# A change to a kernel

A Trainium2 kernel in Tile for eight cores. Each change is traced through the code before it is run; then its result is given, and at the end why.

## The inputs

From the reference program:

~~~python
D_MODEL = 1024
BATCH = 1
SEQ = 1024
DEPTH = 1
M_HEADS = 4
M_QK = 128
M_V = 256
M_CHUNK = 128
A_HEADS = 8
A_DH = 64
A_DV = 2 * A_DH
Q_BLOCK = 128
ROPE_THETA = 10000.0
D_FF = 2816
CONV_W = 3
EPS = 1e-6
M_QK_W = M_HEADS * M_QK
M_V_W = M_HEADS * M_V
N_GATE = 4 * M_HEADS
A_QK_W = A_HEADS * 2 * A_DH
A_V_W = A_HEADS * A_DV
SPLITS = (M_QK_W, M_QK_W, M_V_W, M_V_W, N_GATE, A_QK_W, A_QK_W, A_V_W, D_MODEL, D_MODEL)
D_IN = sum(SPLITS)
kernel_name = "hybrid_mlstm_diffattn_convffn_encoder"
_first_inputs = setup_float32
_narrow_inputs = setup_float32
~~~

The reference program's inputs, by name, type and shape, before any split over the cores:

~~~text
x: bfloat16 [1, 1024, 1024]
norm1: bfloat16 [1, 1024]
w_in: bfloat16 [1, 1024, 8208]
gate_bias: bfloat16 [1, 16]
m_out_norm: bfloat16 [1, 1024]
q_norm: bfloat16 [1, 64]
k_norm: bfloat16 [1, 64]
lam_q1: bfloat16 [1, 64]
lam_k1: bfloat16 [1, 64]
lam_q2: bfloat16 [1, 64]
lam_k2: bfloat16 [1, 64]
a_out_norm: bfloat16 [1, 128]
p_a: bfloat16 [1, 1024, 1024]
p_b: bfloat16 [1, 1024, 1024]
w_o: bfloat16 [1, 1024, 1024]
norm2: bfloat16 [1, 1024]
w_up: bfloat16 [1, 1024, 5632]
conv_w: bfloat16 [1, 3, 1, 5632]
conv_b: bfloat16 [1, 5632]
w_down: bfloat16 [1, 2816, 1024]
~~~

## The kernel

This version passes the check below.

~~~python
import math
import ml_dtypes
import numpy as np
import concourse.bass as bass
from concourse import mybir
from concourse.libnrt import (
    PhysicalAddress,
    get_dma_mask_from_physical,
    logical_to_physical_core_id,
)
from concourse.kernels.custom_comms.mesh import (
    tile_mesh_allgather_device,
    tile_mesh_alltoall_device,
)
BF = mybir.dt.bfloat16
F16 = mybir.dt.float16
F32 = mybir.dt.float32
I32 = mybir.dt.int32
AF = mybir.ActivationFunctionType
ALU = mybir.AluOpType
AX = mybir.AxisListType
G8 = [list(range(8))]
EPS = 1e-6
LAM0 = 0.8 - 0.6 * math.exp(-0.3 * 0)
NODE = 128
def _plan(slot):
    phys = [logical_to_physical_core_id(lg, slot, trn_type="TRN2") for lg in range(NODE)]
    res = {}
    for lg in range(NODE):
        first = lg - lg % 8
        masks = [get_dma_mask_from_physical(phys[first + r], phys[first]) for r in range(8)]
        total = sum(bin(m).count("1") for m in masks)
        res[phys[lg]] = (lg % 8, phys[first], masks[lg % 8], total)
    return [res[p] for p in range(NODE)]
def input_shard_spec():
    return {}
def _consts():
    ident = np.eye(128, dtype=np.float32)
    s = np.arange(128)[:, None]
    l = np.arange(128)[None, :]
    mask = np.concatenate([np.where(s <= l, 0.0, -1e30), np.where(s >= l, 0.0, -1e30)], axis=1)
    sel = np.zeros((128, 8, 128), np.float32)
    for c in range(8):
        for b in (0, 32, 64):
            sel[b + c, c, :] = 1.0
    com = np.concatenate([ident, mask, sel.reshape(128, 1024)], axis=1).astype(ml_dtypes.bfloat16)
    cpc = np.zeros((8, 128, 14), np.float32)
    for p in range(8):
        cpc[p, :, p // 2] = 1.0
        cpc[p, :, 4 + 2 * (p // 2)] = 1.0
        cpc[p, :, 5 + 2 * (p // 2)] = 1.0
        cpc[p, :, 12] = 0.0 if p == 0 else 1.0
        cpc[p, :, 13] = 0.0 if p == 7 else 1.0
    pos = np.arange(1024, dtype=np.float32)
    inv = (np.float32(10000.0) ** (-np.arange(0, 64, 2, dtype=np.float32) / np.float32(64))).astype(np.float32)
    ang = pos[:, None] * inv[None, :]
    cs = np.concatenate([np.cos(ang), np.sin(ang)], axis=1).astype(np.float32)
    return ident, com, cpc, cs
def kernel(tc, ins, outs):
    nc = tc.nc
    V, S, P, T = nc.vector, nc.scalar, nc.gpsimd, nc.tensor
    sy = nc.sync
    id_np, com_np, cpc_np, cs_np = _consts()
    id_d = nc.inline_tensor(id_np, name="k_id")
    com_d = nc.inline_tensor(com_np, name="k_com")
    cpc_d = nc.inline_tensor(cpc_np.reshape(8 * 128, 14), name="k_cpc")
    cs_d = nc.inline_tensor(cs_np, name="k_cs")
    x = ins["x"][0]
    w_in = ins["w_in"][0]
    out = outs[0][0]
    pid = sy.partition_id()
    p128 = pid * 128
    h128 = (pid // 2) * 128
    def rsqrt(pool, xin, n, tag, iters=2):
        p = xin.shape[0]
        ii = pool.tile([p, n], I32, name=tag + "_i")
        y = pool.tile([p, n], F32, name=tag + "_y")
        a = pool.tile([p, n], F32, name=tag + "_a")
        V.tensor_scalar(ii[:], xin.bitcast(I32), 1, None, ALU.logical_shift_right)
        V.tensor_scalar(y[:].bitcast(I32), ii[:], -1.0, 1597463007.0, ALU.mult, ALU.add)
        for _ in range(iters):
            V.tensor_tensor(a[:], y[:], y[:], ALU.mult)
            V.scalar_tensor_tensor(a[:], a[:], -0.5, xin, ALU.mult, ALU.mult)
            V.scalar_tensor_tensor(y[:], a[:], 1.5, y[:], ALU.add, ALU.mult)
        return y
    def kp(ap):
        return ap.rearrange("(k p) c -> p k c", p=128)
    KB = 1024
    nbytes = lambda sh, dt: -(-int(np.prod(sh[1:])) * (2 if dt in (BF, F16) else 4) // 32) * 32
    with tc.sbuf_pool(name="cst", bufs=1) as C, \
         tc.sbuf_pool(name="sml", bufs=1) as A, \
         tc.sbuf_pool(name="rot", bufs=2) as R, \
         tc.sbuf_pool(name="big", bufs=1, reuse_waits="tile") as M, \
         tc.psum_pool(name="psM", bufs=3, reuse_waits="tile") as PM, \
         tc.psum_pool(name="psC", bufs=1, reuse_waits="tile") as PC, \
         tc.psum_pool(name="psT", bufs=2, reuse_waits="tile") as PT, \
         tc.psum_pool(name="ps1", bufs=2, reuse_waits="tile") as P1:
        class Region:
            def __init__(self, lo):
                self.o = lo
            def __call__(self, shape, dt, name):
                t = M.tile(shape, dt, name=name, offset=self.o)
                self.o += nbytes(shape, dt)
                return t
        at = lambda off, shape, dt, name: M.tile(shape, dt, name=name, offset=off)
        O_PA, O_PB, O_WO, O_G0, O_G1 = 0, 16 * KB, 32 * KB, 48 * KB, 66 * KB
        O_G2 = 84 * KB + 512
        O_ML = O_G2 + 18 * KB + 512
        O_AT = O_ML + 38 * KB + 640 + 32
        O_TM = O_AT + 34 * KB + 128
        comb = C.tile([128, 384], BF, name="comb")
        identf_t = C.tile([128, 128], F32, name="identf")
        cpc = C.tile([128, 14], F32, name="cpc")
        identh = C.tile([128, 128], F16, name="identh")
        onesb = C.tile([128, 128], BF, name="onesb")
        n12 = C.tile([128, 17], F32, name="n12")
        vt = C.tile([128, 4, 44], F32, name="vt")
        xTo = C.tile([128, 8, 130], BF, name="xTo")
        hTa = C.tile([128, 8, 130], BF, name="hTa")
        hTb = C.tile([128, 8, 130], BF, name="hTb")
        tg = C.tile([128, 8, 260], BF, name="tg")
        identf = identf_t[:]
        identb = comb[:, 0:128]
        maskn = comb[:, 128:384]
        vb = A.tile([128, 528], BF, name="vb")
        nraw = A.tile([17, 128], BF, name="nraw")
        pm = lambda shape=(128, 512), dt=F32: PM.tile(list(shape), dt, name="pm")
        p1_ = lambda shape=(128, 512), dt=F32: P1.tile(list(shape), dt, name="p1")
        pc_ = lambda shape=(128, 512), dt=F32: PC.tile(list(shape), dt, name="pc")
        pt_ = lambda shape=(128, 512), dt=F32: PT.tile(list(shape), dt, name="pt")
        xr = at(O_PA, [128, 8, 1024], BF, "xr")
        xnT = at(O_G1, [128, 8, 1024], F16, "xnT")
        rw = Region(O_G2)
        Wm = rw([128, 8, 16], BF, "Wm")
        Wa = rw([128, 8, 512], BF, "Wa")
        Wb = rw([128, 8, 384], BF, "Wb")
        Wg = rw([128, 8, 256], BF, "Wg")
        ml = Region(O_ML)
        qkv = ml([128, 8, 385], BF, "qkv")
        o_qT = ml.o
        qT = ml([128, 1024], BF, "qT")
        kT = ml([128, 1024], BF, "kT")
        ml.o += 32
        ha = at(o_qT, [128, 8, 128], BF, "ha")
        sba = at(o_qT + 2 * KB, [128, 8, 130], BF, "sba")
        mog = ml([128, 8, 128], BF, "mog")
        Cb = ml([128, 2, 8, 129], BF, "Cb")
        o_hh = ml.o
        kw = ml([128, 2, 8, 128], BF, "kw")
        hh = at(o_hh, [128, 8, 128], F32, "hh")
        o_gr = ml.o
        gr = ml([8, 4, 128], F32, "gr")
        t1, t2, bb, ee, MM, mu = [ml([8, 2, 128], F32, n) for n in ("t1", "t2", "bb", "ee", "MM", "mu")]
        o_rows = ml.o
        rows = ml([8, 4, 2, 128], F32, "rows")
        spr = [ml([8, 2, 128], F32, f"spr{i}") for i in range(3)]
        NM, ES, IW = [ml([72, 2, 128], BF, n) for n in ("NM", "ES", "IW")]
        selb = ml([72, 8, 128], BF, "selb")
        assert ml.o <= O_AT, ml.o
        ra = Region(O_AT)
        o_pT0 = ra.o
        Ct = ra([128, 8, 2, 64], F16, "Ct")
        St = ra([128, 8, 2, 64], F16, "St")
        qkr = ra([128, 8, 256], F16, "qkr")
        o_cs = ra.o
        cs = ra([128, 8, 64], F32, "cs")
        sbb = ra([128, 8, 130], BF, "sbb")
        o_pT1 = ra.o
        rA = ra([128, 16, 2, 64], F16, "rA")
        rB = ra([128, 16, 2, 64], F16, "rB")
        va = ra([128, 8, 130], F16, "va")
        qTc = [ra([128, 1024], F16, f"qTc{i}") for i in range(2)]
        kTc = [ra([128, 1024], F16, f"kTc{i}") for i in range(2)]
        oo = ra([128, 8, 128], F32, "oo")
        assert ra.o <= O_TM, (ra.o, O_TM)
        tgt = at(O_PB, [128, 8, 256], BF, "tgt")
        sbg = at(O_TM, [128, 8, 260], BF, "sbg")
        def xload(c):
            sy.dma_start(out=xr[:, c, :], in_=x[c * 128:(c + 1) * 128, :])
        def wload(dst, col):
            sy.dma_start(out=dst, in_=kp(w_in[:, bass.ds(col, 128)]))
        def bload(o, n, ap):
            sy.dma_start(out=vb[:, o:o + n], in_=ap.unsqueeze(0).to_broadcast([128, n]))
        sy.dma_start(out=comb[:], in_=com_d[:, 0:384])
        xload(0)
        sy.dma_start(out=nraw[0:8, :], in_=ins["norm1"][0].rearrange("(j p) -> j p", p=128))
        sy.dma_start(out=nraw[8:16, :], in_=ins["norm2"][0].rearrange("(j p) -> j p", p=128))
        sy.dma_start(out=nraw[16:17, :], in_=ins["a_out_norm"][0].unsqueeze(0))
        for c in range(1, 8):
            xload(c)
        sy.dma_start(out=Wm[:], in_=kp(w_in[:, 3072:3088]))
        for i in range(3):
            wload(Wb[:, :, i * 128:(i + 1) * 128], p128 + 3088 + 1024 * i)
        wload(Wa[:, :, 0:128], h128)
        wload(Wa[:, :, 128:256], h128 + 512)
        wload(Wa[:, :, 256:384], p128 + 1024)
        wload(Wa[:, :, 384:512], p128 + 2048)
        bload(0, 16, ins["gate_bias"][0])
        sy.dma_start(out=cpc[:], in_=cpc_d[bass.ds(p128, 128), :])
        sy.dma_start(out=identf_t[:], in_=id_d[:, :])
        sy.dma_start(out=cs[:], in_=cs_d[:, :].rearrange("(c p) f -> p c f", p=128))
        bload(16, 128, ins["m_out_norm"][0, bass.ds(p128, 128)])
        sy.dma_start(out=selb[:], in_=com_d[0:72, 384:1408].rearrange("p (c l) -> p c l", c=8))
        bload(144, 64, ins["q_norm"][0])
        bload(208, 64, ins["k_norm"][0])
        for i, nm in enumerate(("lam_q1", "lam_k1", "lam_q2", "lam_k2")):
            bload(272 + 64 * i, 64, ins[nm][0])
        wload(Wg[:, :, 0:128], p128 + 6160)
        wload(Wg[:, :, 128:256], p128 + 7184)
        wup = ins["w_up"][0]
        wdn = ins["w_down"][0]
        groups = [(g * 3, min(3, 22 - g * 3)) for g in range(8)]
        G = {}
        def gload(g, off):
            b0, n = groups[g]
            wua = at(off, [128, 8, 2, n * 128], BF, f"wua{g}")
            wd = at(off + n * 4 * KB, [128, n, 1024], BF, f"wd{g}")
            ld = sy.dma_start(out=wua[:, :, 1, :], in_=kp(wup[:, 2816 + b0 * 128:2816 + (b0 + n) * 128]))
            sy.dma_start(out=wua[:, :, 0, :], in_=kp(wup[:, b0 * 128:(b0 + n) * 128]))
            sy.dma_start(out=wd[:], in_=wdn[b0 * 128:(b0 + n) * 128, :].rearrange("(k p) c -> p k c", p=128))
            G[g] = (wua, wd)
            return ld
        V.tensor_copy(identh[:], identb)
        V.memset(onesb[:], 1.0)
        pn = pm((128, 1024), BF)
        T.transpose(pn[:, 0:17], nraw[:], identb[0:17, 0:17])
        V.tensor_copy(n12[:], pn[:, 0:17])
        anT = C.tile([128, 1], F32, name="anT")
        V.tensor_scalar(anT[:], n12[:, 16:17], 1.0 - LAM0, None, ALU.mult)
        ss = A.tile([128, 8], F32, name="ss")
        px = [f((128, 1024), BF) for f in (pm, pt_, pm, pt_, pm, p1_, pc_, p1_)]
        for c in range(8):
            jk = at(O_AT + (c % 2) * 2 * KB, [128, 1024], BF, f"jx{c}")
            if c in (1, 3, 5):
                V.tensor_tensor_reduce(out=jk[:], in0=xr[:, c, :], in1=xr[:, c, :], scale=1.0, scalar=0.0,
                                       op0=ALU.mult, op1=ALU.add, accum_out=ss[:, c:c + 1])
            else:
                S.activation(jk[:], xr[:, c, :], AF.Square, accum_out=ss[:, c:c + 1])
            for j in range(8):
                T.transpose(px[j][:, c * 128:(c + 1) * 128], xr[:, c, j * 128:(j + 1) * 128], identb)
        for j in range(8):
            if j in (2, 5, 7):
                S.activation(xnT[:, j, :], px[j][:], AF.Copy, scale=n12[:, j:j + 1])
            else:
                V.tensor_scalar(xnT[:, j, :], px[j][:], n12[:, j:j + 1], None, ALU.mult)
        V.tensor_scalar(ss[:], ss[:], 1.0 / 1024, EPS, ALU.mult, ALU.add)
        rx = rsqrt(A, ss[:], 8, "rx")
        rxh = A.tile([128, 8], F32, name="rxh")
        V.tensor_scalar(rxh[:], rx[:], 0.5, None, ALU.mult)
        wo = at(O_WO, [128, 8, 1024], BF, "wo")
        pa = at(O_PA, [128, 8, 1024], BF, "pa")
        pb = at(O_PB, [128, 8, 1024], BF, "pb")
        gload(0, O_G0)
        sy.dma_start(out=wo[:], in_=kp(ins["w_o"][0]))
        sy.dma_start(out=pa[:], in_=kp(ins["p_a"][0]))
        def xc(k, c):
            return xnT[:, k, c * 128:(c + 1) * 128]
        def attn_tables():
            for qk in range(2):
                g = A.tile([128, 64], F32, name=f"g{qk}")
                P.tensor_scalar(g[:], vb[:, 144 + 64 * qk:208 + 64 * qk], 0.125 if qk == 0 else 1.0, None, ALU.mult)
                ng = A.tile([128, 32], F32, name=f"ng{qk}")
                P.tensor_scalar(ng[:], g[:, 32:64], -1.0, None, ALU.mult)
                b8 = lambda ap: ap.unsqueeze(1).to_broadcast([128, 8, 32])
                P.tensor_tensor(Ct[:, :, qk, 0:32], cs[:, :, 0:32], b8(g[:, 0:32]), ALU.mult)
                P.tensor_tensor(Ct[:, :, qk, 32:64], cs[:, :, 0:32], b8(g[:, 32:64]), ALU.mult)
                P.tensor_tensor(St[:, :, qk, 0:32], cs[:, :, 32:64], b8(ng[:]), ALU.mult)
                P.tensor_tensor(St[:, :, qk, 32:64], cs[:, :, 32:64], b8(g[:, 0:32]), ALU.mult)
        pmg = pc_()
        for c in range(8):
            for k in range(8):
                T.matmul(pmg[:, c * 16:(c + 1) * 16], lhsT=xc(k, c), rhs=Wm[:, k, :], start=(k == 0), stop=(k == 7))
        gt = A.tile([128, 8, 16], F32, name="gt")
        V.tensor_tensor(gt[:], pmg[:, 0:128].rearrange("p (c g) -> p c g", c=8),
                        rx[:].unsqueeze(2).to_broadcast([128, 8, 16]), ALU.mult)
        V.tensor_tensor(gt[:], gt[:], vb[:, 0:16].unsqueeze(1).to_broadcast([128, 8, 16]), ALU.add)
        gt4 = gt[:].rearrange("p c (t h) -> p (c t) h", h=4)
        V.tensor_tensor(gt4, gt4, cpc[:, 0:4].unsqueeze(1).to_broadcast([128, 32, 4]), ALU.mult)
        g4 = A.tile([128, 8, 4], F32, name="g4")
        V.tensor_reduce(g4[:].rearrange("p c t -> p (c t)"), gt4, AX.X, ALU.add)
        P.memset(qkv[:, :, 384:385], 1.0)
        v1 = qkv[:, :, 256:385]
        def proj_m(c):
            ps = pm()
            for k in range(8):
                T.matmul(ps[:], lhsT=xc(k, c), rhs=Wa[:, k, :], start=(k == 0), stop=(k == 7))
            S.activation(qkv[:, c, 0:384], ps[:, 0:384], AF.Copy, scale=rx[:, c:c + 1])
            S.activation(mog[:, c, :], ps[:, 384:512], AF.Tanh, scale=rxh[:, c:c + 1])
        pg = pc_()
        for t in range(4):
            T.matmul(pg[0:8, t * 128:(t + 1) * 128], lhsT=g4[:, :, t], rhs=identf, start=True, stop=True)
        V.tensor_copy(gr[:].rearrange("p a b -> p (a b)"), pg[0:8, :])
        ig = gr[:].rearrange("p (d t) l -> p d t l", t=2)[:, :, 0, :]
        fg = gr[:].rearrange("p (d t) l -> p d t l", t=2)[:, :, 1, :]
        V.tensor_scalar(t1[:], fg, -1.0, None, ALU.mult)
        V.tensor_tensor(t1[:], t1[:], fg, ALU.min)
        S.activation(t1[:], t1[:], AF.Exp)
        S.activation(t1[:], t1[:], AF.Ln, bias=1.0)
        V.tensor_scalar(t2[:], fg, 0.0, None, ALU.min)
        V.tensor_tensor(t2[:], t2[:], t1[:], ALU.subtract)
        for d in range(2):
            o = slice(None) if d == 0 else slice(None, None, -1)
            V.tensor_tensor_scan(bb[:, d, o], t2[:, d, o], t2[:, d, o], 0.0, ALU.add, ALU.bypass)
        V.tensor_tensor(ee[:], ig, bb[:], ALU.subtract)
        for d in range(2):
            o = slice(None) if d == 0 else slice(None, None, -1)
            V.tensor_tensor_scan(MM[:, d, o], ee[:, d, o], ee[:, d, o], -3e38, ALU.max, ALU.bypass)
        lasts = A.tile([8, 4], F32, name="lasts")
        for d, e in ((0, 127), (1, 0)):
            V.tensor_copy(lasts[:, 2 * d:2 * d + 1], bb[:, d, e:e + 1])
            V.tensor_copy(lasts[:, 2 * d + 1:2 * d + 2], MM[:, d, e:e + 1])
        pl = pc_()
        for q in range(4):
            T.matmul(pl[0:1, q * 8:q * 8 + 8], lhsT=lasts[:, q:q + 1], rhs=identf[0:8, 0:8], start=True, stop=True)
        lr = A.tile([1, 4, 8], F32, name="lr")
        V.tensor_copy(lr[:].rearrange("p a b -> p (a b)"), pl[0:1, 0:32])
        mp = A.tile([1, 2, 10], F32, name="mp")
        V.memset(mp[:], 0.0)
        V.tensor_tensor_scan(mp[:, 0, 1:9], lr[:, 1, :], lr[:, 0, :], 0.0, ALU.max, ALU.add)
        V.tensor_tensor_scan(mp[:, 1, 7::-1], lr[:, 3, ::-1], lr[:, 2, ::-1], 0.0, ALU.max, ALU.add)
        pl2 = pc_()
        T.matmul(pl2[0:8, 0:1], lhsT=mp[:, 0, 0:8], rhs=identf[0:1, 0:1], start=True, stop=True)
        T.matmul(pl2[0:8, 1:2], lhsT=mp[:, 1, 1:9], rhs=identf[0:1, 0:1], start=True, stop=True)
        mpc = A.tile([8, 2], F32, name="mpc")
        V.tensor_copy(mpc[:], pl2[0:8, 0:2])
        nkap = A.tile([8, 2], F32, name="nkap")
        for d, e in ((0, 127), (1, 0)):
            V.tensor_scalar(mu[:, d, :], MM[:, d, :], mpc[:, d:d + 1], None, ALU.max)
            V.tensor_scalar(nkap[:, d:d + 1], mu[:, d, e:e + 1], -1.0, None, ALU.mult)
        dec = A.tile([8, 2], F32, name="dec")
        V.tensor_tensor(dec[:], mpc[:], nkap[:], ALU.add)
        S.activation(dec[:], dec[:], AF.Exp)
        for d in range(2):
            S.activation(rows[:, 0, d, :], ee[:, d, :], AF.Exp, bias=nkap[:, d:d + 1])
            S.activation(rows[:, 1, d, :], mu[:, d, :], AF.Exp, bias=mpc[:, d:d + 1], scale=-1.0)
        V.tensor_tensor(t1[:], bb[:], mu[:], ALU.add)
        V.tensor_scalar(t1[:], t1[:], -80.0, None, ALU.max)
        S.activation(rows[:, 2, :, :], t1[:], AF.Exp, scale=-1.0)
        V.tensor_scalar(rows[:, 3, :, :], mu[:], -1.0, None, ALU.mult)
        def split3(src, t, r):
            P.memset(t[:], 0.0)
            V.tensor_copy(t[0:8], src)
            V.tensor_tensor(r[:], src, t[0:8], ALU.subtract)
            V.tensor_copy(t[32:40], r[:])
            V.tensor_tensor(r[:], r[:], t[32:40], ALU.subtract)
            V.tensor_copy(t[64:72], r[:])
        split3(rows[:, 3, :, :], NM, spr[0])
        split3(ee[:], ES, spr[1])
        split3(rows[:, 1, :, :], IW, spr[2])
        pcx = pc_()
        for qi, q in enumerate((0, 2)):
            for d in range(2):
                o = (qi * 2 + d) * 8
                T.matmul(pcx[:, o:o + 8], lhsT=rows[:, q, d, :], rhs=identf[0:8, 0:8], start=True, stop=True)
        ddec = A.tile([8, 2, 8], F32, name="ddec")
        ones8 = at(o_qT, [8, 128], F32, "ones8")
        V.memset(ones8[:], 1.0)
        for d in range(2):
            V.tensor_scalar(ddec[:, d, :], identf[0:8, 0:8], dec[:, d:d + 1], None, ALU.mult)
            T.matmul(pcx[:, 32 + d * 8:40 + d * 8], lhsT=ones8[:], rhs=ddec[:, d, :], start=True, stop=True)
        cols = A.tile([128, 6, 8], F32, name="cols")
        V.tensor_copy(cols[:].rearrange("p a b -> p (a b)"), pcx[:, 0:48])
        wk = lambda d, c: cols[:, d, c:c + 1]
        decc = lambda d, c: cols[:, 4 + d, c:c + 1]
        lm = A.tile([128, 2], F32, name="lm")
        lj = A.tile([128, 64], F32, name="lj")
        for i in range(2):
            V.tensor_tensor(lj[:], vb[:, 272 + 128 * i:336 + 128 * i], vb[:, 336 + 128 * i:400 + 128 * i], ALU.mult)
            V.tensor_reduce(lm[:, i:i + 1], lj[:], AX.X, ALU.add)
        S.activation(lm[:], lm[:], AF.Exp)
        nlam = A.tile([128, 1], F32, name="nlam")
        V.tensor_tensor(nlam[:], lm[:, 1:2], lm[:, 0:1], ALU.subtract)
        V.tensor_scalar(nlam[:], nlam[:], -LAM0, None, ALU.add)
        P.memset(va[:, :, 128:130], 1.0)
        sq = rB[:].rearrange("p a b d -> p (a b d)").bitcast(BF).rearrange("p (c f) -> p c f", c=8)
        for c in range(8):
            ps = (p1_ if c % 2 else pt_)()
            for k in range(8):
                T.matmul(ps[:, 0:384], lhsT=xc(k, c), rhs=Wb[:, k, :], start=(k == 0), stop=(k == 7))
            S.activation(qkr[:, c, :], ps[:, 0:256], AF.Copy, scale=rx[:, c:c + 1])
            S.activation(va[:, c, 0:128], ps[:, 256:384], AF.Copy, scale=rx[:, c:c + 1])
            P.tensor_tensor(sq[:, c, :], qkr[:, c, :], qkr[:, c, :], ALU.mult)
        for c in range(8):
            proj_m(c)
        attn_tables()
        qss = A.tile([128, 32], F32, name="qss")
        V.tensor_reduce(qss[:], sq.rearrange("p c (g d) -> p (c g) d", d=64), AX.X, ALU.add)
        V.tensor_scalar(qss[:], qss[:], 1.0 / 64, EPS, ALU.mult, ALU.add)
        qrr = rsqrt(A, qss[:], 32, "qrr")
        qn = qkr[:].rearrange("p c (g d) -> p (c g) d", d=64)
        for e, lo, hi in ((V, 0, 20), (P, 20, 32)):
            e.tensor_tensor(qn[:, lo:hi, :], qn[:, lo:hi, :], qrr[:, lo:hi].unsqueeze(2).to_broadcast([128, hi - lo, 64]), ALU.mult)
        q4 = qn.rearrange("p (a b) d -> p a b d", b=2)
        Cv = Ct[:].rearrange("p c q d -> p (c q) d").unsqueeze(2).to_broadcast([128, 16, 2, 64])
        Sv = St[:].rearrange("p c q d -> p (c q) d").unsqueeze(2).to_broadcast([128, 16, 2, 64])
        for h in range(2):
            w = slice(h * 8, h * 8 + 8)
            P.tensor_tensor(rB[:, w, :, 0:32], q4[:, w, :, 32:64], Sv[:, w, :, 0:32], ALU.mult)
            V.tensor_tensor(rB[:, w, :, 32:64], q4[:, w, :, 0:32], Sv[:, w, :, 32:64], ALU.mult)
            V.tensor_tensor(rA[:, w], q4[:, w], Cv[:, w], ALU.mult)
        P.memset(qTc[0][64:128, :], 0.0)
        P.memset(qTc[1][0:64, :], 0.0)
        P.memset(kTc[0][64:128, :], 1.0)
        P.memset(kTc[1][0:64, :], 1.0)
        rows_of = (slice(0, 64), slice(64, 128))
        mrow_of = (slice(64, 65), slice(0, 1))
        for hf in range(2):
            for qk, dst in ((1, kTc), (0, qTc)):
                pt = (p1_ if qk else pt_)()
                for i in range(4):
                    c = hf * 4 + i
                    o = pt[:, i * 128:(i + 1) * 128]
                    T.matmul(o, lhsT=rA[:, c * 2 + qk].rearrange("p b d -> p (b d)"), rhs=identh[:], start=True, stop=False)
                    T.matmul(o, lhsT=rB[:, c * 2 + qk].rearrange("p b d -> p (b d)"), rhs=identh[:], start=False, stop=True)
                ts = slice(hf * 512, hf * 512 + 512)
                if qk:
                    S.activation(dst[0][rows_of[0], ts], pt[rows_of[0], :], AF.Copy)
                else:
                    V.tensor_copy(dst[0][rows_of[0], ts], pt[rows_of[0], :])
                S.activation(dst[1][rows_of[1], ts], pt[rows_of[1], :], AF.Copy)
        hb = at(o_cs, [128, 8, 128], BF, "hb")
        pT = [[at((o_pT0, o_pT1)[i], [128, 8, 512], F16, f"pT{i}") for i in range(2)], None]
        oss = A.tile([128, 8], F32, name="oss")
        mx2 = A.tile([128, 2, 2, 8], F32, name="mx2")
        mx = A.tile([128, 2, 8], F16, name="mx")
        def pass1(c):
            for n in range(2):
                ps = [p1_(), p1_()] if n or c >= 4 else [pt_(), pt_()]
                for comp in range(2):
                    T.matmul(ps[comp][:], lhsT=qTc[comp][rows_of[comp], c * 128:(c + 1) * 128],
                             rhs=kTc[comp][rows_of[comp], n * 512:(n + 1) * 512], start=True, stop=True)
                for comp in range(2):
                    V.tensor_reduce(mx2[:, comp, n, c:c + 1], ps[comp][:], AX.X, ALU.max, negate=True)
        def mrow(qh, comp):
            q4_ = slice(qh * 4, qh * 4 + 4)
            V.tensor_tensor(mx[:, comp, q4_], mx2[:, comp, 0, q4_], mx2[:, comp, 1, q4_], ALU.min)
            pmx = (pc_ if qh else pt_)()
            for i in range(4):
                T.matmul(pmx[0:1, i * 128:(i + 1) * 128], lhsT=mx[:, comp, qh * 4 + i:qh * 4 + i + 1], rhs=identh[:], start=True, stop=True)
            S.activation(qTc[comp][mrow_of[comp], qh * 512:(qh + 1) * 512], pmx[0:1, :], AF.Copy)
        def pass2(qh, comp, kt):
            ps = pt_()
            T.matmul(ps[:], lhsT=kTc[comp][:, kt * 128:(kt + 1) * 128],
                     rhs=qTc[comp][:, qh * 512:(qh + 1) * 512], start=True, stop=True)
            S.activation(pT[qh][comp][:, kt, :], ps[:], AF.Exp)
        nh = A.tile([128, 8], F32, name="nh")
        P.memset(nh[:], -0.5)
        ov = A.tile([128, 4, 2, 129], F32, name="ov")
        def pv_early(i):
            po = pc_((128, 2, 129))
            for comp in range(2):
                for kt in range(8):
                    T.matmul(po[:, comp, :], lhsT=pT[0][comp][:, kt, i * 128:(i + 1) * 128], rhs=va[:, kt, 0:129],
                             start=(kt == 0), stop=(kt == 7))
            S.activation(ov[:, i].rearrange("p a b -> p (a b)"), po[:].rearrange("p a b -> p (a b)"), AF.Copy)
        def pv_half(qh, part):
            q4_ = slice(qh * 4, qh * 4 + 4)
            if part:
                for i in range(4):
                    c = qh * 4 + i
                    if qh and i > 1:
                        S.activation(hb[:, c, :], oo[:, c, :], AF.Copy, scale=oss[:, c:c + 1])
                    else:
                        V.tensor_scalar(hb[:, c, :], oo[:, c, :], oss[:, c:c + 1], None, ALU.mult)
                return
            rr = R.tile([128, 4, 2], F32, name="rr")
            ot = ov[:, :, 1, 0:128]
            if qh == 0:
                po = [ov[:, i] for i in range(4)]
                V.reciprocal(rr[:], ov[:, :, :, 128])
            else:
                po = [f((128, 2, 129)) for f in (pm, p1_, pm, p1_)]
                def mm(i, comp, kt):
                    T.matmul(po[i][:, comp, :], lhsT=pT[qh][comp][:, kt, i * 128:(i + 1) * 128], rhs=va[:, kt, 0:129],
                             start=(kt == 0), stop=(kt == 7))
                for i in range(4):
                    for kt in range(8):
                        mm(i, 0, kt)
                for kt in range(8):
                    for i in range(4):
                        mm(i, 1, kt)
                for i in range(4):
                    V.reciprocal(rr[:, i, :], po[i][:, :, 128])
            V.tensor_tensor(rr[:, :, 1], rr[:, :, 1], nlam[:].to_broadcast([128, 4]), ALU.mult)
            for i in range(4):
                if qh and i % 2 == 0:
                    S.activation(ot[:, i, :], po[i][:, 1, 0:128], AF.Copy, scale=rr[:, i, 1:2])
                else:
                    V.tensor_scalar(ot[:, i, :], po[i][:, 1, 0:128], rr[:, i, 1:2], None, ALU.mult)
            for i in range(4):
                c = qh * 4 + i
                V.scalar_tensor_tensor(oo[:, c, :], po[i][:, 0, 0:128], rr[:, i, 0:1], ot[:, i, :], ALU.mult, ALU.add)
                jk = R.tile([128, 128], BF, name="jk4", bufs=1)
                if qh:
                    S.activation(jk[:], oo[:, c, :], AF.Square, accum_out=oss[:, c:c + 1])
                else:
                    V.tensor_tensor_reduce(out=jk[:], in0=oo[:, c, :], in1=oo[:, c, :], scale=1.0, scalar=0.0,
                                           op0=ALU.mult, op1=ALU.add, accum_out=oss[:, c:c + 1])
            V.tensor_scalar(oss[:, q4_], oss[:, q4_], 1.0 / 128, EPS, ALU.mult, ALU.add)
            P.tensor_tensor(oss[:, q4_], oss[:, q4_], nh[:, 0:4], ALU.pow)
        for m, dst in ((1, kT), (0, qT)):
            pt = pm((128, 1024), BF)
            for c in range(8):
                T.transpose(pt[:, c * 128:(c + 1) * 128], qkv[:, c, m * 128:(m + 1) * 128], identb)
            if m:
                S.activation(dst[:], pt[:], AF.Copy, scale=128.0 ** -0.5)
            else:
                V.tensor_copy(dst[:], pt[:])
        for i in range(7):
            V.tensor_scalar(kw[:, 0, i, :], qkv[:, i, 128:256], wk(0, i), 128.0 ** -0.5, ALU.mult, ALU.mult)
            P.tensor_scalar(kw[:, 1, 7 - i, :], qkv[:, 7 - i, 128:256], wk(1, 7 - i), 128.0 ** -0.5, ALU.mult, ALU.mult)
        sc = at(o_gr, [128, 8, 128], F32, "sc")
        for u in range(2):
            pn_ = pm()
            for i in range(4):
                ts = slice((u * 4 + i) * 128, (u * 4 + i + 1) * 128)
                T.matmul(pn_[:, i * 128:(i + 1) * 128], lhsT=kT[:, ts], rhs=qT[:, ts], start=True, stop=True)
            S.activation(sc[:, u * 4:u * 4 + 4, :].rearrange("p a b -> p (a b)"), pn_[:], AF.Copy)
        we = at(O_PB + 4 * KB, [128, 8, 2, 128], BF, "we")
        for c in range(0, 8, 2):
            pw = pm((128, 2, 2, 128))
            for cc in range(2):
                pww = pw[:, cc].rearrange("p d l -> p (d l)")
                T.matmul(pww, lhsT=selb[:, c + cc, :], rhs=NM[:].rearrange("p d l -> p (d l)"), start=True, stop=False)
                T.matmul(pww, lhsT=identb, rhs=maskn, start=False, stop=False)
                for d in range(2):
                    T.matmul(pw[:, cc, d, :], lhsT=ES[:, d, :], rhs=selb[:, c + cc, :], start=False, stop=(d == 1))
            wc = we[:, c:c + 2]
            S.activation(wc.rearrange("p c a b -> p (c a b)"), pw[:].rearrange("p c a b -> p (c a b)"), AF.Exp)
            P.tensor_tensor(wc, wc, sc[:, c:c + 2, :].unsqueeze(2).to_broadcast([128, 2, 2, 128]), ALU.mult)
        qw = at(o_gr + 4 * KB, [128, 4, 2, 256], BF, "qw")
        for u in range(4):
            pn_ = pm((128, 2, 256))
            for i in range(2):
                T.matmul(pn_[:, :, i * 128:(i + 1) * 128], lhsT=selb[:, u * 2 + i, :], rhs=IW[:], start=True, stop=True)
            V.tensor_tensor(qw[:, u], pn_[:], qT[:, u * 256:u * 256 + 256].unsqueeze(1).to_broadcast([128, 2, 256]), ALU.mult)
        cur = [None, None]
        pv = [None, None]
        for i in range(7):
            for d in range(2):
                c = i if d == 0 else 7 - i
                if i % 3 == 0:
                    pv[d] = pm((128, 3, 129))
                    for ii in range(min(3, 7 - i)):
                        c2 = c + ii if d == 0 else c - ii
                        T.matmul(pv[d][:, ii, :], lhsT=kw[:, d, c2, :], rhs=v1[:, c2, :], start=True, stop=True)
                nxt = c + 1 if d == 0 else c - 1
                cn = R.tile([128, 129], F32, name=f"cst{d}")
                if i == 0:
                    V.tensor_copy(cn[:], pv[d][:, 0, :])
                else:
                    V.scalar_tensor_tensor(cn[:], cur[d][:], decc(d, c), pv[d][:, i % 3, :], ALU.mult, ALU.add)
                P.tensor_copy(Cb[:, d, nxt, :], cn[:])
                cur[d] = cn
        gm = A.tile([128, 128], BF, name="gm")
        P.tensor_scalar(gm[:], vb[:, 16:144], 0.5, None, ALU.mult)
        P.tensor_scalar(mog[:], mog[:], 1.0, None, ALU.add)
        P.tensor_tensor(mog[:], mog[:], gm[:].unsqueeze(1).to_broadcast([128, 8, 128]), ALU.mult)
        for c in range(4):
            pass1(c)
        for comp in range(2):
            mrow(0, comp)
        xown = at(o_rows, [128, 1024], BF, "xown")
        vraw = at(o_rows + 4 * KB, [44, 4, 128], BF, "vraw")
        sy.dma_start(out=vraw[:, 0:3, :], in_=ins["conv_w"][0, :, 0, :].rearrange("t (j p) -> j t p", p=128))
        sy.dma_start(out=vraw[:, 3, :], in_=ins["conv_b"][0].rearrange("(j p) -> j p", p=128))
        xhal = at(o_rows + 2 * KB, [2, 1024], BF, "xhal")
        sy.dma_start(out=xown[:], in_=x[bass.ds(p128, 128), :])
        sy.dma_start(out=xhal[0:1, :], in_=x[bass.ds((p128 + 1023) % 1024, 1), :])
        sy.dma_start(out=xhal[1:2, :], in_=x[bass.ds((p128 + 128) % 1024, 1), :])
        P.memset(sbg[:, 0, 0:260:130], 0.0)
        P.memset(sbg[:, 7, 129:260:130], 0.0)
        for c in range(8):
            ps = pc_()
            for k in range(8):
                T.matmul(ps[:, 0:256], lhsT=xc(k, c), rhs=Wg[:, k, :], start=(k == 0), stop=(k == 7))
            S.activation(tgt[:, c, :], ps[:, 0:256], AF.Tanh, scale=rxh[:, c:c + 1])
        for m in range(2):
            pt = pc_((128, 1024), BF)
            for c in range(8):
                T.transpose(pt[:, c * 128:(c + 1) * 128], tgt[:, c, m * 128:(m + 1) * 128], identb)
            S.activation(sbg[:, :, m * 130 + 1:m * 130 + 129], pt[:].rearrange("p (c l) -> p c l", c=8), AF.Copy)
        P.tensor_copy(sbg[:, 1:8, 0:260:130], sbg[:, 0:7, 128:260:130])
        P.tensor_copy(sbg[:, 0:7, 129:260:130], sbg[:, 1:8, 1:260:130])
        gload(2, O_G2)
        pT[1] = [at(O_G1 + i * 8 * KB, [128, 8, 512], F16, f"pT1{i}") for i in range(2)]
        sy.dma_start(out=pb[:], in_=kp(ins["p_b"][0]))
        pt = pc_((128, 1024), BF)
        for j in range(8):
            T.transpose(pt[:, j * 128:(j + 1) * 128], xown[:, j * 128:(j + 1) * 128], identb)
        S.activation(xTo[:, :, 1:129], pt[:].rearrange("p (j l) -> p j l", j=8), AF.Copy)
        pt = pc_((128, 1024), BF)
        for j in range(8):
            T.transpose(pt[:, j * 2:(j + 1) * 2], xhal[:, j * 128:(j + 1) * 128], identb[0:2, 0:2])
        for t in range(4):
            T.transpose(pt[:, 16 + 44 * t:16 + 44 * (t + 1)], vraw[:, t, :], identb[0:44, 0:44])
        p2 = pt[:, 0:16].rearrange("p (j l) -> p j l", j=8)
        V.tensor_scalar(xTo[:, :, 0:1], p2[:, :, 0:1], cpc[:, 12:13], None, ALU.mult)
        V.tensor_scalar(xTo[:, :, 129:130], p2[:, :, 1:2], cpc[:, 13:14], None, ALU.mult)
        V.tensor_copy(vt[:].rearrange("p a b -> p (a b)"), pt[:, 16:16 + 176])
        hss = A.tile([128, 8], F32, name="hss")
        for c in range(8):
            cs_ = slice(c * 128, (c + 1) * 128)
            pn_ = pm()
            pnv = pn_[:, 0:258].rearrange("p (d v) -> p d v", d=2)
            for d in range(2):
                last = (c == 0 and d == 0) or (c == 7 and d == 1)
                T.matmul(pnv[:, d, :], lhsT=we[:, c, d, :], rhs=v1[:, c, :], start=True, stop=last)
                if not last:
                    T.matmul(pnv[:, d, :], lhsT=qw[:, c // 2, d, (c % 2) * 128:(c % 2) * 128 + 128], rhs=Cb[:, d, c, :], start=False, stop=True)
            dn = R.tile([128, 2], F32, name="dn")
            S.activation(dn[:], pnv[:, :, 128], AF.Abs)
            V.tensor_tensor(dn[:], dn[:], cols[:, 2:4, c], ALU.max)
            V.reciprocal(dn[:], dn[:])
            ht = R.tile([128, 128], F32, name="ht")
            S.activation(ht[:], pnv[:, 0, 0:128], AF.Copy, scale=dn[:, 0:1])
            V.scalar_tensor_tensor(hh[:, c, :], pnv[:, 1, 0:128], dn[:, 1:2], ht[:], ALU.mult, ALU.add)
            jk = R.tile([128, 128], BF, name="jk3", bufs=1)
            S.activation(jk[:], hh[:, c, :], AF.Square, accum_out=hss[:, c:c + 1])
        for c in range(4):
            pass1(4 + c)
            for u in range(4):
                pass2(0, c // 2, (c % 2) * 4 + u)
        for comp in range(2):
            mrow(1, comp)
        for i in range(4):
            pv_early(i)
        tile_mesh_alltoall_device(tc, tg[:], sbg[:], replica_groups=G8)
        hssa = A.tile([128, 8, 8], F32, name="hssa")
        tile_mesh_allgather_device(tc, hssa[:], hss[:], "R p f -> S p R f", replica_groups=G8)
        P.tensor_tensor(hh[:], hh[:], mog[:], ALU.mult)
        def send_half(h, src, sb, scale, pool):
            pt = pool((128, 512), BF)
            for c in range(4):
                T.transpose(pt[:, c * 128:(c + 1) * 128], src[:, h * 4 + c, :], identb)
            p3 = pt[:].rearrange("p (c l) -> p c l", c=4)
            S.activation(sb[:, h * 4:h * 4 + 4, 1:129], p3, AF.Copy, scale=scale)
            if h == 0:
                P.memset(sb[:, 0:1, 0:1], 0.0)
                P.memset(sb[:, 7:8, 129:130], 0.0)
                V.tensor_scalar(sb[:, 1:5, 0:1], p3[:, :, 127:128], scale, None, ALU.mult)
                V.tensor_scalar(sb[:, 0:3, 129:130], p3[:, 1:4, 0:1], scale, None, ALU.mult)
            else:
                V.tensor_scalar(sb[:, 5:8, 0:1], p3[:, 0:3, 127:128], scale, None, ALU.mult)
                V.tensor_scalar(sb[:, 3:7, 129:130], p3[:, :, 0:1], scale, None, ALU.mult)
        for comp in range(2):
            for kt in range(8):
                pass2(1, comp, kt)
        with tc.manual_schedule(engines={mybir.EngineType.DVE}):
            hsm = A.tile([128, 8, 8], F32, name="hsm")
            V.tensor_tensor(hsm[:], hssa[:].rearrange("p r c -> p c r"),
                            cpc[:, 4:12].unsqueeze(1).to_broadcast([128, 8, 8]), ALU.mult)
            hs2 = A.tile([128, 8], F32, name="hs2")
            V.tensor_reduce(hs2[:], hsm[:], AX.X, ALU.add)
            V.tensor_scalar(hs2[:], hs2[:], 1.0 / 256, EPS, ALU.mult, ALU.add)
            P.tensor_tensor(hs2[:], hs2[:], nh[:], ALU.pow)
            pv_half(0, 0)
            for c in range(8):
                V.tensor_scalar(ha[:, c, :], hh[:, c, :], hs2[:, c:c + 1], None, ALU.mult)
            for h in range(2):
                send_half(h, ha, sba, 1.0, pm if h else pc_)
            tile_mesh_alltoall_device(tc, hTa[:], sba[:], replica_groups=G8)
            pv_half(0, 1)
            send_half(0, hb, sbb, anT[:, 0:1], pc_)
            pv_half(1, 0)
            pv_half(1, 1)
            send_half(1, hb, sbb, anT[:, 0:1], pt_)
            tile_mesh_alltoall_device(tc, hTb[:], sbb[:], replica_groups=G8)
        first = gload(5, O_AT)
        with tc.issue_after(first.ins):
            gload(1, O_G1)
            gload(3, O_ML)
            gload(4, O_ML + 18 * KB)
        cnt = [0]
        def pnext(shape):
            cnt[0] += 1
            return (pm, p1_, pm, pc_, pm, p1_)[cnt[0] % 6](shape)
        W3 = [(0, 3), (3, 3), (6, 2)]
        def proj(wt, rhs, evac):
            for (b0, n) in W3:
                pg = pnext((128, 3, 130))
                for i in range(n):
                    b = b0 + i
                    for k in range(8):
                        T.matmul(pg[:, i, :], lhsT=wt[:, k, b * 128:(b + 1) * 128], rhs=rhs[:, k, :],
                                 start=(k == 0), stop=(k == 7))
                evac(b0, n, pg)
        z1 = Region(O_TM)
        yT = z1([128, 8, 130], F32, "yT")
        z2 = Region(O_AT + 18 * KB)
        yb = z2([128, 8, 130], BF, "yb")
        x2 = z2([128, 8, 130], F32, "x2")
        x2s = z2([128, 8, 130], BF, "x2s")
        yt_ = [z2([128, 3, 130], F32, f"yt{i}") for i in range(2)]
        xn2 = z2([128, 8, 130], F16, "xn2")
        ms = z2([128, 130], F32, "ms2")
        assert z2.o <= O_TM
        proj(pa, hTa,
             lambda b0, n, pg: V.scalar_tensor_tensor(yT[:, b0:b0 + n, :], tg[:, b0:b0 + n, 0:130], 1.0, pg[:, 0:n, :], ALU.add, ALU.mult))
        def evb(b0, n, pg):
            t = yt_[(b0 // 3) % 2]
            V.scalar_tensor_tensor(t[:, 0:n, :], tg[:, b0:b0 + n, 130:260], 1.0, pg[:, 0:n, :], ALU.add, ALU.mult)
            V.tensor_tensor(yb[:, b0:b0 + n, :], t[:, 0:n, :], yT[:, b0:b0 + n, :], ALU.add)
        proj(pb, hTb, evb)
        gload(6, O_PA + 6 * KB)
        gload(7, O_PA + 24 * KB)
        def evo(b0, n, pg):
            V.scalar_tensor_tensor(x2[:, b0:b0 + n, :], pg[:, 0:n, :], 0.5, xTo[:, b0:b0 + n, :], ALU.mult, ALU.add)
            S.activation(x2s[:, b0:b0 + n, :], x2[:, b0:b0 + n, :], AF.Square)
        proj(wo, yb, evo)
        pss = pnext((128, 130))
        for j in range(8):
            T.matmul(pss[:], lhsT=onesb[:], rhs=x2s[:, j, :], start=(j == 0), stop=(j == 7))
        V.tensor_scalar(ms[:], pss[:], 1.0 / 1024, EPS, ALU.mult, ALU.add)
        z3 = Region(O_WO)
        class Z:
            tile = staticmethod(lambda sh, dt, name: z3(sh, dt, name))
        r2 = rsqrt(Z, ms[:], 130, "r2")
        for j in range(8):
            V.scalar_tensor_tensor(xn2[:, j, :], x2[:, j, :], n12[:, 8 + j:9 + j], r2[:], ALU.mult, ALU.mult)
        xhi = z3([128, 8, 128], BF, "xhi")
        xlo = z3([128, 8, 128], BF, "xlo")
        P.tensor_copy(xhi[:], x2[:, :, 1:129])
        P.tensor_tensor(xlo[:], x2[:, :, 1:129], xhi[:], ALU.subtract)
        pd = [pt_(), pt_()]
        cvs = [[z3([128, 3, 128], F16, f"cv{a}{b}") for a in range(2)] for b in range(2)]
        z5 = Region(O_PA + 2 * KB)
        gls = [z5([128, 3, 128], F16, f"gl{b}") for b in range(2)]
        hfs = [z3([128, 3, 128], BF, f"hf{b}") for b in range(8)]
        z4 = Region(O_PA)
        fin = [z4([128, 512], BF, f"fin{n}") for n in range(2)]
        assert z3.o <= O_G0
        def up(g):
            b0, n = groups[g]
            wua, wd = G[g]
            cv = cvs[g % 2]
            for ag in (1, 0):
                pg = pnext((128, 3, 130))
                for i in range(n):
                    for k in range(8):
                        T.matmul(pg[:, i, :], lhsT=wua[:, k, ag, i * 128:(i + 1) * 128], rhs=xn2[:, k, :],
                                 start=(k == 0), stop=(k == 7))
                for i in range(n):
                    b = ag * 22 + b0 + i
                    S.activation(cv[ag][:, i, :], pg[:, i, 1:129], AF.Identity, scale=vt[:, 1, b:b + 1], bias=vt[:, 3, b:b + 1])
                    V.scalar_tensor_tensor(cv[ag][:, i, :], pg[:, i, 0:128], vt[:, 0, b:b + 1], cv[ag][:, i, :], ALU.mult, ALU.add)
                    V.scalar_tensor_tensor(cv[ag][:, i, :], pg[:, i, 2:130], vt[:, 2, b:b + 1], cv[ag][:, i, :], ALU.mult, ALU.add)
                if ag == 1:
                    S.activation(gls[g % 2][:, 0:n, :], cv[1][:, 0:n, :], AF.Gelu_apprx_tanh)
            V.tensor_tensor(hfs[g][:, 0:n, :], gls[g % 2][:, 0:n, :], cv[0][:, 0:n, :], ALU.mult)
        def down(g, nn):
            b0, n = groups[g]
            wua, wd = G[g]
            for i in range(n):
                T.matmul(pd[nn][:], lhsT=hfs[g][:, i, :], rhs=wd[:, i, nn * 512:(nn + 1) * 512],
                         start=False, stop=(b0 + i == 21), skip_group_check=True)
        allo = []
        for g in range(8):
            up(g)
            if g == 0:
                for n in range(2):
                    for jj in range(4):
                        j = n * 4 + jj
                        T.matmul(pd[n][:, jj * 128:(jj + 1) * 128], lhsT=xhi[:, j, :], rhs=identb, start=(jj == 0), stop=False, skip_group_check=True)
                        T.matmul(pd[n][:, jj * 128:(jj + 1) * 128], lhsT=xlo[:, j, :], rhs=identb, start=False, stop=False, skip_group_check=True)
            if g in (3, 4):
                allo.append(at((O_G0, O_G1)[g - 3], [128, 8, 512], BF, f"allo{g - 3}"))
                P.memset(allo[-1][:], 0.0)
            if g:
                down(g - 1, 0)
        for g in range(4):
            down(g, 1)
        down(7, 0)
        for g in range(4, 8):
            down(g, 1)
        progs = [_plan(0), _plan(1)]
        with tc.collective(replica_groups=G8, shared_outs=[allo[0][:], allo[1][:]], sems=2) as tcc:
            for n in range(2):
                if n:
                    V.tensor_copy(fin[n][:], pd[n][:])
                else:
                    S.activation(fin[n][:], pd[n][:], AF.Copy)
                for arm in tc.SwitchCoreId([mybir.EngineType.Pool], n=NODE if progs[0] == progs[1] else 4 * NODE):
                    rank, dst, mask, total = progs[arm.node_id_4 & 1][arm.pa.phys]
                    to = PhysicalAddress.from_phys(dst, node_id=arm.node_id_4)
                    tcc.remote_dma(allo[n][:, rank, :], fin[n][:], remote_sem=tcc.sems[n], pid=to.pnc, routing_id=to.rid, dma_engine_mask=mask)
                    if rank == 0:
                        tcc.wait_inc(tcc.sems[n], total, acquire=[allo[n][:]])
                sy.dma_start(out=out[:, n * 512:(n + 1) * 512].rearrange("(r p) f -> p r f", p=128), in_=allo[n][:])
~~~

## The check

Each version is built for the chip and then run in the instruction-level simulator with its race detector on. The run must end, and the outputs must be finite and agree with the reference within bounds. A version can fail by a data race, a semaphore race, a deadlock, NaN or inf, wrong values, a read of memory that it has not written, or a refusal by the build. The simulator fills memory that was never written with NaN and refuses most reads of bytes that still belong to an earlier tile. Tile gives a tile its slot at its first write; tiles of one tag take their slots in the order in which the code first writes them, while other ready work may be reordered; a deadlock over slots is found when the kernel is built. The race detector takes semaphore waits and drains, with what follows from them, as order. Queue order serves between TensorE's matmuls and transposes, except in the row-tile case below; on another engine it does not order a compute instruction's write after an earlier compute instruction's read, whatever the distance. It also counts as data races, when nothing orders them, two engines on one PSUM bank and 32-partition quadrant, reads included; two matmuls from different row tiles of one tiling mode into one bank and quadrant; and two Pool instructions in which different Q7 cores both read or both write the same 16 partitions, the cores being counted from each operand's start partition. A wait on an engine's compute instruction covers its earlier compute instructions. Most reads of SBUF or PSUM bytes last written under another tensor's name are refused, padding included.

## Change 1, to the kernel above

~~~diff
--- before.py
+++ after.py
@@ -516,18 +516,6 @@
                 ts = slice((u * 4 + i) * 128, (u * 4 + i + 1) * 128)
                 T.matmul(pn_[:, i * 128:(i + 1) * 128], lhsT=kT[:, ts], rhs=qT[:, ts], start=True, stop=True)
             S.activation(sc[:, u * 4:u * 4 + 4, :].rearrange("p a b -> p (a b)"), pn_[:], AF.Copy)
-        we = at(O_PB + 4 * KB, [128, 8, 2, 128], BF, "we")
-        for c in range(0, 8, 2):
-            pw = pm((128, 2, 2, 128))
-            for cc in range(2):
-                pww = pw[:, cc].rearrange("p d l -> p (d l)")
-                T.matmul(pww, lhsT=selb[:, c + cc, :], rhs=NM[:].rearrange("p d l -> p (d l)"), start=True, stop=False)
-                T.matmul(pww, lhsT=identb, rhs=maskn, start=False, stop=False)
-                for d in range(2):
-                    T.matmul(pw[:, cc, d, :], lhsT=ES[:, d, :], rhs=selb[:, c + cc, :], start=False, stop=(d == 1))
-            wc = we[:, c:c + 2]
-            S.activation(wc.rearrange("p c a b -> p (c a b)"), pw[:].rearrange("p c a b -> p (c a b)"), AF.Exp)
-            P.tensor_tensor(wc, wc, sc[:, c:c + 2, :].unsqueeze(2).to_broadcast([128, 2, 2, 128]), ALU.mult)
         qw = at(o_gr + 4 * KB, [128, 4, 2, 256], BF, "qw")
         for u in range(4):
             pn_ = pm((128, 2, 256))
@@ -552,6 +540,18 @@
                     V.scalar_tensor_tensor(cn[:], cur[d][:], decc(d, c), pv[d][:, i % 3, :], ALU.mult, ALU.add)
                 P.tensor_copy(Cb[:, d, nxt, :], cn[:])
                 cur[d] = cn
+        we = at(O_PB + 4 * KB, [128, 8, 2, 128], BF, "we")
+        for c in range(0, 8, 2):
+            pw = pm((128, 2, 2, 128))
+            for cc in range(2):
+                pww = pw[:, cc].rearrange("p d l -> p (d l)")
+                T.matmul(pww, lhsT=selb[:, c + cc, :], rhs=NM[:].rearrange("p d l -> p (d l)"), start=True, stop=False)
+                T.matmul(pww, lhsT=identb, rhs=maskn, start=False, stop=False)
+                for d in range(2):
+                    T.matmul(pw[:, cc, d, :], lhsT=ES[:, d, :], rhs=selb[:, c + cc, :], start=False, stop=(d == 1))
+            wc = we[:, c:c + 2]
+            S.activation(wc.rearrange("p c a b -> p (c a b)"), pw[:].rearrange("p c a b -> p (c a b)"), AF.Exp)
+            P.tensor_tensor(wc, wc, sc[:, c:c + 2, :].unsqueeze(2).to_broadcast([128, 2, 2, 128]), ALU.mult)
         gm = A.tile([128, 128], BF, name="gm")
         P.tensor_scalar(gm[:], vb[:, 16:144], 0.5, None, ALU.mult)
         P.tensor_scalar(mog[:], mog[:], 1.0, None, ALU.add)
@@ -584,21 +584,8 @@
         P.tensor_copy(sbg[:, 0:7, 129:260:130], sbg[:, 1:8, 1:260:130])
         gload(2, O_G2)
         pT[1] = [at(O_G1 + i * 8 * KB, [128, 8, 512], F16, f"pT1{i}") for i in range(2)]
-        sy.dma_start(out=pb[:], in_=kp(ins["p_b"][0]))
-        pt = pc_((128, 1024), BF)
-        for j in range(8):
-            T.transpose(pt[:, j * 128:(j + 1) * 128], xown[:, j * 128:(j + 1) * 128], identb)
-        S.activation(xTo[:, :, 1:129], pt[:].rearrange("p (j l) -> p j l", j=8), AF.Copy)
-        pt = pc_((128, 1024), BF)
-        for j in range(8):
-            T.transpose(pt[:, j * 2:(j + 1) * 2], xhal[:, j * 128:(j + 1) * 128], identb[0:2, 0:2])
-        for t in range(4):
-            T.transpose(pt[:, 16 + 44 * t:16 + 44 * (t + 1)], vraw[:, t, :], identb[0:44, 0:44])
-        p2 = pt[:, 0:16].rearrange("p (j l) -> p j l", j=8)
-        V.tensor_scalar(xTo[:, :, 0:1], p2[:, :, 0:1], cpc[:, 12:13], None, ALU.mult)
-        V.tensor_scalar(xTo[:, :, 129:130], p2[:, :, 1:2], cpc[:, 13:14], None, ALU.mult)
-        V.tensor_copy(vt[:].rearrange("p a b -> p (a b)"), pt[:, 16:16 + 176])
         hss = A.tile([128, 8], F32, name="hss")
+        hq = at(O_PB + 8 * KB, [128, 8, 128], F32, "hq")
         for c in range(8):
             cs_ = slice(c * 128, (c + 1) * 128)
             pn_ = pm()
@@ -615,8 +602,7 @@
             ht = R.tile([128, 128], F32, name="ht")
             S.activation(ht[:], pnv[:, 0, 0:128], AF.Copy, scale=dn[:, 0:1])
             V.scalar_tensor_tensor(hh[:, c, :], pnv[:, 1, 0:128], dn[:, 1:2], ht[:], ALU.mult, ALU.add)
-            jk = R.tile([128, 128], BF, name="jk3", bufs=1)
-            S.activation(jk[:], hh[:, c, :], AF.Square, accum_out=hss[:, c:c + 1])
+            P.tensor_tensor(hq[:, c, :], hh[:, c, :], hh[:, c, :], ALU.mult)
         for c in range(4):
             pass1(4 + c)
             for u in range(4):
@@ -626,6 +612,8 @@
         for i in range(4):
             pv_early(i)
         tile_mesh_alltoall_device(tc, tg[:], sbg[:], replica_groups=G8)
+        V.tensor_reduce(hss[:], hq[:], AX.X, ALU.add)
+        sy.dma_start(out=pb[:], in_=kp(ins["p_b"][0]))
         hssa = A.tile([128, 8, 8], F32, name="hssa")
         tile_mesh_allgather_device(tc, hssa[:], hss[:], "R p f -> S p R f", replica_groups=G8)
         P.tensor_tensor(hh[:], hh[:], mog[:], ALU.mult)
@@ -654,12 +642,25 @@
             V.tensor_reduce(hs2[:], hsm[:], AX.X, ALU.add)
             V.tensor_scalar(hs2[:], hs2[:], 1.0 / 256, EPS, ALU.mult, ALU.add)
             P.tensor_tensor(hs2[:], hs2[:], nh[:], ALU.pow)
-            pv_half(0, 0)
+            pt = pm((128, 1024), BF)
+            for j in range(8):
+                T.transpose(pt[:, j * 128:(j + 1) * 128], xown[:, j * 128:(j + 1) * 128], identb)
+            V.tensor_copy(xTo[:, :, 1:129], pt[:].rearrange("p (j l) -> p j l", j=8))
+            pt = pm((128, 1024), BF)
+            for j in range(8):
+                T.transpose(pt[:, j * 2:(j + 1) * 2], xhal[:, j * 128:(j + 1) * 128], identb[0:2, 0:2])
+            for t in range(4):
+                T.transpose(pt[:, 16 + 44 * t:16 + 44 * (t + 1)], vraw[:, t, :], identb[0:44, 0:44])
+            p2 = pt[:, 0:16].rearrange("p (j l) -> p j l", j=8)
+            V.tensor_scalar(xTo[:, :, 0:1], p2[:, :, 0:1], cpc[:, 12:13], None, ALU.mult)
+            V.tensor_scalar(xTo[:, :, 129:130], p2[:, :, 1:2], cpc[:, 13:14], None, ALU.mult)
+            V.tensor_copy(vt[:].rearrange("p a b -> p (a b)"), pt[:, 16:16 + 176])
             for c in range(8):
                 V.tensor_scalar(ha[:, c, :], hh[:, c, :], hs2[:, c:c + 1], None, ALU.mult)
             for h in range(2):
                 send_half(h, ha, sba, 1.0, pm if h else pc_)
             tile_mesh_alltoall_device(tc, hTa[:], sba[:], replica_groups=G8)
+            pv_half(0, 0)
             pv_half(0, 1)
             send_half(0, hb, sbb, anT[:, 0:1], pc_)
             pv_half(1, 0)
~~~

### Trace

1. The hunks, in order.
 - a/b. The `we` block moves from before `qw` to after the state loop. It touches the `pm` tag (3 slots), `NM`, `ES`, `selb`, `sc` and `we`.
 - c. The `pb` load, the transposes of `xown`/`xhal`/`vraw` (two `pc` tiles) and the writes of `xTo`, `vt` leave their place. `hq`, [128, 8, 128] F32 at `O_PB + 8 * KB`, is new.
 - d. The ACT square with `accum_out=hss` and its scratch `jk3` become `P.tensor_tensor(hq...)`.
 - e. After the `tg` exchange come `V.tensor_reduce(hss[:], hq[:], ...)` and then the `pb` load.
 - f. The transposes and the `xTo`/`vt` writes enter the DVE manual section, on two `pm` tiles. The main copy goes from ACT to DVE.
 - g. `pv_half(0, 0)` moves after the `hTa` exchange.

2. Hunks a/b, memory. Is something the block reads overwritten before its new place? The region offsets from `O_ML` are: qkv 6176, qT and kT 4096, pad 32, mog 2048, Cb 4128, kw 4096. So `o_gr` = 20576 and `o_rows` = 20576 + 2048 + 6*1024 = 28768. `sc` holds 20576..24672 and `qw` holds 24672..28768, so they abut without overlap. `qw` covers bb, MM, mu and `ee` (25696..26720). The block reads `ES`, which `split3(ee[:], ES, spr[1])` filled, and does not read `ee`. `xown`, `xhal` and `vraw` cover rows and spr[0], 28768..33888, while `NM` begins at 28768 + 4096 + 3072 = 35936. `sc`, `NM`, `ES` and `selb` all survive until `gload(4, O_ML + 18 * KB)`, written much later, whose first write waits for their releases. This closes.

3. Hunks a/b, PSUM. Can the three `pm` slots lock up? First-write order is now 2 `sc` tiles, 4 `qw` tiles, then `pv[0]`, `pv[1]` at i=0, again at i=3 and i=6, then 4 `pw`.
 - At i=0 the two pv tiles hold two slots.
 - At i=3 `pv[0]` takes the third slot, or the one freed by the i=2 read. `pv[1]` takes a slot whose DVE readers at i=0..2 depend on earlier matmuls, `cur` and `cols`.
 - At i=6 one matmul goes into each of two tiles, since `min(3, 7 - i)` is 1.
 - The first `pw` waits for the oldest pv tile, freed by `cn` writes that need nothing from `we`.
 The state recurrence reads `kw`, `v1` and `cols`, none of which comes from `we`. No cycle arises. The first `we` reader outside the block is still later: `lhsT=we[:, c, d, :]` in the chunk loop.

4. Hunk c, the bytes of `hq`. It takes 8*128*4 = 4096 bytes at 24..28 KB. `tgt` is at 16..20 KB, `we` at 20..24 KB, and `xr`/`pa` end at 16 KB. The overlapping later tiles are `pb` (16..32 KB), and `gload(7, O_PA + 24 * KB)`, one block of 6 KB at 24..30 KB. No earlier tile lies at 24..28 KB. All eight rows are written by c=0..7 before the reduce reads them.

5. Does `pb` overwrite a live `tgt`, `we` or `hq`? Its load is now written after the last reader of each: the tgt transposes, the chunk loop's `we` matmuls, and the `hq` reduce. Its first write needs their releases, each depending on all accessors. None of those accessors needs `pb`, whose first reader is `proj(pb, hTb, evb)`. This closes, and the order is plainer than before.

6. Hunk d, legality and value. `hh` and `hq` are both F32 in SBUF, starting at partition 0, so GpSimd keeps clear of PSUM and every core serves its own 16 partitions. The reduce over the last axis turns [128,8,128] into [128,8], exactly the sum of squares that the ACT accumulator gave per chunk. `hss` is F32, so no low-precision accumulation arises. It is fully written before `tile_mesh_allgather_device(tc, hssa[:], hss[:], ...)`.

7. A new same-engine hazard: Pool reads `hh` for `hq`, and later Pool writes it in `P.tensor_tensor(hh[:], hh[:], mog[:], ALU.mult)`. Formerly the reader was ACT. Is the write ordered after the read? Queue order would not serve. The pair is however a plain write-after-read on a tracked tile, and Tile's dependency hook records such pairs and generates the waits; nothing here lies inside a critical section. The last `hq` product covers the earlier seven when waited upon. For core ownership, all operands start at partition 0, so the same core touches the same 16 partitions in each. Closed by the tracked access to `hh`.

8. Does the square see the unscaled `hh`? The gated `hh` is written after the allgather call, and the in-place write must follow the eight reads. The original had the same order with the ACT reader, so `hs2` keeps its meaning.

9. Hunk f, sources. `xown` and `vraw` are loaded before the gate loop, as is each row of `xhal`. Between there and the new transposes, does another tile claim 28768..33888 past `O_ML`? Only `gload(4, ...)` at 18432..36864 does, and it is written after the manual section. `sba`, at `o_qT + 2 * KB`, ends before mog: it starts at 6176 + 2048 = 8224 and takes 2080 bytes, to 10304, which is exactly where the 32-byte pad after kT ends. It misses them.

10. Hunk f, operands. A `pm((128, 1024), BF)` tile is 2 KiB, one bank. The second tile uses columns 0..15 and 16..191, with even counts and even starts (16, 60, 104, 148), so each transpose's 2-byte pairs are aligned words, as the Trainium skill's PSUM page requires for them to land in place. The reads by `V.tensor_copy` and `V.tensor_scalar` take one PSUM tensor each; outputs go to SBUF. `xTo` columns 0, 1..128 and 129 are all written before `evo` reads them, and `vt` before `up(0)`.

11. Hunk f, slots under the fixed DVE order. The DVE sequence is hsm, hs2, xTo copy, two halo scalings, vt, eight `ha`, the sends. The `pm` sequence is pt, pt, send half h=1, then po[0] and po[2]. Could the early transposes hold slots that the front of the DVE list needs? hsm waits for `hssa`, hence `hss`, `hq`, and the chunk loop's `pm` tiles. Those are first written before the two pt tiles, so they got slots first. Once hsm and hs2 run, both pt tiles drain, then send_half(1), then the po pair. `pass2(1, ...)` uses `pt_`, and does not wait on them. No cycle.

12. The `pc` tag loses two tiles. Its order is now gates, mrow(1) twice, four `pv_early`, ha half 0, hb half 0. Each has an ACT or DVE evacuation that precedes the next in the DVE list, so one slot suffices.

13. Hunk g. `pv_half(0, 0)` reads `ov` (written by ACT in `pv_early`) and writes `ot`, the second half of `ov`, `oo` and `oss[:, 0:4]`. Its next users, `pv_half(0, 1)` and `pv_half(1, 0)`, still follow. The `ha` path reads `hh` and `hs2` only, so putting it first starves nothing. The three collectives after the allgather keep their order on all cores.

14. Weighing. No fault was followed to a failure. The riskiest new access is the Pool read of `hh` against the Pool in-place write in step 7. It closes on Tile's write-after-read tracking and the shared start partition. Second is `pb` over `hq`, closed by its place after the reduce together with the release rule. The forecast is that the version builds, runs to the end and agrees with the reference.

Verdict before the run: it passes the check (chance of passing: 86 in 100).

### Result

The version passed the check.

## Why change 1 passed

A near version deadlocked:

~~~text
concourse.bass_interp.DeadlockException: Deadlock detected!
Tile allo0_2314 (needed by I-2315, InstMemset from kernel.py::769) is waiting for a slot of tag 'offset=49152 bytes=8192 bufs=1 align_bytes=32' of pool 'big' (bufs=1); live tiles on the bytes of that tag's free slots: wua0_333.
Tile hq_1146 (needed by I-1158, InstTensorTensor from kernel.py::606) is waiting for a slot of tag 'offset=24576 bytes=4096 bufs=1 align_bytes=32' of pool 'big' (bufs=1); live tiles on the bytes of that tag's free slots: pb_332.
[cut]
~~~

From that version to this one:

~~~diff
--- before.py
+++ after.py
@@ -585,5 +585,4 @@
         gload(2, O_G2)
         pT[1] = [at(O_G1 + i * 8 * KB, [128, 8, 512], F16, f"pT1{i}") for i in range(2)]
-        sy.dma_start(out=pb[:], in_=kp(ins["p_b"][0]))
         hss = A.tile([128, 8], F32, name="hss")
         hq = at(O_PB + 8 * KB, [128, 8, 128], F32, "hq")
@@ -615,4 +614,5 @@
         tile_mesh_alltoall_device(tc, tg[:], sbg[:], replica_groups=G8)
         V.tensor_reduce(hss[:], hq[:], AX.X, ALU.add)
+        sy.dma_start(out=pb[:], in_=kp(ins["p_b"][0]))
         hssa = A.tile([128, 8, 8], F32, name="hssa")
         tile_mesh_allgather_device(tc, hssa[:], hss[:], "R p f -> S p R f", replica_groups=G8)
~~~

`hq` and `pb` share bytes: `hq` takes 24 to 28 KB, `pb` 16 to 32 KB. The danger is which is first written first, since a tile gets its slot at its first write.

In the near version the `pb` load stood above the chunk loop, so `pb` claimed the bytes before the first `P.tensor_tensor(hq[:, c, :], ...)`. The message names this: `hq_1146` waits, live tile `pb_332`. `pb` is released only after its last reader, `proj(pb, hTb, evb)`. That needs `hTb`, hence the sends in the DVE manual section. Its list begins with `hsm`, which reads `hssa`, gathered from `hss`, reduced from `hq`. The circle closes. The message's `allo0` line, waiting for `wua0_333`, is likely a consequence: `up(0)` needs `xn2`, which comes after `proj(pb, ...)`.

Here the load follows `V.tensor_reduce(hss[:], hq[:], AX.X, ALU.add)`. `hq` takes the bytes first, its last reader comes before the load, and none of its accessors needs `pb`. The kernel before the change had no `hq`, so its early load could only wait for `tgt` and `we`, whose readers do not need `pb`.

The slot rule comes from the check's text, the blocked pair from the message.

On a chip. No chip run of this version is shown, and a pass in the simulator leaves that open.

The trace in hindsight. The forecast was right. Steps 4 and 5 decided it: they set `pb` over `hq` and showed the load after the reduce, with "None of those accessors needs `pb`".

Step 2 says of `selb` too that `gload(4, ...)` "waits for their releases"; that load covers 18432 to 36864, and `selb` begins at 37472. Step 12's "evacuation that precedes the next in the DVE list" is false for the gates, `mrow(1)` and `pv_early`: their sixteen evacuations (ten, two and four) are `S.activation` on ACT, outside that list. Neither touches the finding.

Step 14 ranks the Pool rewrite of `hh` first; the near run shows the place of the `pb` load was the sharper risk. The pass settles, for the checker, steps 7 and 11.

To carry over. When a new scratch tile is placed on bytes of a tile at a fixed offset, compare the two first writes in code order, then ask whether the earlier tile's last reader depends on the later one.
